# A change to a kernel

A Trainium2 kernel in raw Bass. Each change is traced through the code before it is run; then its result is given, and at the end why.

## The inputs

From the reference program:

~~~python
D_MODEL = 1024
BATCH = 1
SEQ = 256
DEPTH = 2
GRID_W = 64
CTX_LEN = 256
N_MIXERS = 2
EXPAND = 2
D_INNER = EXPAND * D_MODEL
HG_HEAD_DIM = 128
HG_HEADS = D_INNER // HG_HEAD_DIM
HG_CHUNK = 32
N_HG_LAYERS = (DEPTH + 1) // 2
MLA_NOPE_DIM = 128
MLA_ROPE_DIM = 64
MLA_V_DIM = 128
MLA_HEADS = D_INNER // MLA_V_DIM
MLA_Q_RANK = D_MODEL // 4
MLA_KV_RANK = D_MODEL // 8
MLA_SCALE = (MLA_NOPE_DIM + MLA_ROPE_DIM) ** -0.5
N_MLA_LAYERS = DEPTH // 2
ROPE_THETA = 10000.0
ROPE_AXIS_DIM = MLA_ROPE_DIM // 2
Q_BLOCK = 128
NORM_EPS = 1e-6
N_Q_HEADS = 8
N_KV_HEADS = 2
HEAD_DIM = 64
Q_PER_KV = N_Q_HEADS // N_KV_HEADS
ATTN_WIDTH = N_Q_HEADS * HEAD_DIM
KV_WIDTH = N_KV_HEADS * HEAD_DIM
WINDOW = 128
BLOCK = 128
ROPE_BASE = 10000.0
POOL_GROUPS = 4
POOL_GROUP_DIM = 64
POOL_WIDTH = POOL_GROUPS * POOL_GROUP_DIM
POOL_WINDOWS = (2, 4, 8, 16)
FOURIER_GROUPS = 4
FOURIER_GROUP_DIM = 64
FOURIER_WIDTH = FOURIER_GROUPS * FOURIER_GROUP_DIM
N_BRANCHES = 3
D_FF = 2816
def setup_inputs(seed=0):
    out = dict(first_inputs(seed))
    for name, value in second_inputs(seed + 1).items():
        if name != "x":
            out[name + "_2"] = value
    return out
def setup_inputs(seed=0):
    import zlib
    import numpy as np
    out = dict(_drawn_inputs(seed))
    spreads = {}
    factors = {'mla_qa_norm': 2.774,
     'ctx_2': 4.292,
     'norm_mix_2': 8.0,
     'norm_ffn_2': 8.0,
     'attn_sink_2': 8.0,
     'pool_scale_2': 8.0}
    for name, (base, spread) in spreads.items():
        noise = np.random.default_rng([zlib.crc32(name.encode()), seed]).standard_normal(out[name].shape)
        drawn = base * np.exp(spread * noise) if base else spread * noise
        out[name] = __import__('jax').numpy.asarray(drawn.astype(out[name].dtype))
    for name, factor in factors.items():
        out[name] = (out[name] * factor).astype(out[name].dtype)
    return out
~~~

## The kernel

This version passes the check below. Parts that the changes do not touch are left out, as marked.

~~~python
import concourse.bass as bass
from concourse import mybir
from contextlib import ExitStack, contextmanager
import numpy as np
D = 1024
KT = D // 128
CTX = 256
LAT = 256
T = CTX + LAT
NG = T // 128
EPS = 1e-6
HG_HEADS = 16
# ... lines 13 to 17 left out
QB_W = 192
# ... lines 19 to 23 left out
FT = D_FF // 128
# ... lines 25 to 31 left out
def raised(n):
    return n + 1
class Steps:
    def __init__(self, eng, sem):
        self.eng, self.sem, self.n = eng, sem, 0
    def mark(self, ins):
        self.n = self.n + 1
        ins.then_inc(self.sem, 1)
    def settle(self):
        self.eng.wait_ge(self.sem, self.n)
    def link(self, ins):
        self.mark(ins)
        self.settle()
    @contextmanager
    def loop(self, first, end, per):
        base = self.n
        with self.eng.Fori(first, end) as i:
            self.n = base + (i - first) * per
            yield i
            if self.max_of(self.n) != base + (end - 1 - first) * per + per:
                raise ValueError(f"a turn links {self.max_of(self.n) - base - (end - 1 - first) * per} steps")
        self.n = base + (end - first) * per
# ... lines 54 to 60 left out
        self.stages, self.count, self.loads = {}, 0, [0] * len(loaded)
# ... lines 62 to 68 left out
        self.stages[name] = dict(slots=slots, words=words, turns=turns, parts=parts, first=self.count, first_slot=first_slot, at=at,
                                 loads=self.loads[first_slot:first_slot + slots], need=need, total=total, turned=turned)
# ... lines 71 to 80 left out
    def wait_loaded(self, eng, name, j, turn):
        s = self.stages[name]
        eng.wait_ge(self.loaded[s["first_slot"] + j], s["loads"][j] + 16 * s["parts"][j] * (turn + 1))
# ... lines 84 to 104 left out
def build(nc, w, const, out):
    F32, I32 = mybir.dt.float32, mybir.dt.int32
    ALU, ACT, AX = mybir.AluOpType, mybir.ActivationFunctionType, mybir.AxisListType.X
    V, S, PE = nc.vector, nc.scalar, nc.tensor
    ctx = ExitStack()
    with ctx:
        def sb(name, words, dt=F32):
            return ctx.enter_context(nc.sbuf_tensor(name, [128, words], dt))[:, :]
        def sem(name):
            return ctx.enter_context(nc.semaphore(name))
        ps = ctx.enter_context(nc.psum_tensor("ps", [128, 8, 512], F32))[:, :, :]
        STAT = 7
        def view(ap, *dims, at=0):
            return bass.AP(ap.tensor, ap.offset + at, [list(ap.ap[0])] + [list(d) for d in dims])
# ... lines 119 to 121 left out
        hT = sb("hT", KT * T).rearrange("p (k t) -> p k t", k=KT)
# ... lines 123 to 136 left out
        root = sb("root", T)
        sink = sb("sink", 16)
        ARENA = 29100
        arena = sb("arena", ARENA)
# ... lines 141 to 148 left out
        at = Place()
# ... lines 150 to 152 left out
        at = Place()
# ... lines 154 to 175 left out
        at = Place()
# ... lines 177 to 190 left out
        mla_end = at.at
        y_sq = arena[:, 8192:12288].rearrange("p (k t) -> p k t", k=8)
        z_sq = Pm.rearrange("p b t -> p (b t)").rearrange("p (k t) -> p k t", k=8)
        at = Place()
# ... lines 195 to 205 stand in the diff
        nsink = at(16)
        fcs = at(2 * T).rearrange("p (b t) -> p b t", b=2)
        b_tables = at.at
        if mla_end > b_tables:
# ... lines 210 to 212 left out
        amask = at(256).rearrange("p (g t) -> p g t", g=2)
        poolm = at(2 * 4 * 256).rearrange("p (s g t) -> p s g t", s=2, g=4)
        dftm = at(2 * 512).rearrange("p (s t) -> p s t", s=2)
        dftc = at(256).rearrange("p (a t) -> p a t", a=2)
# ... lines 217 to 224 stand in the diff
        hid = at(FT * T).rearrange("p (f t) -> p f t", f=FT)
        acc = at(4 * T).rearrange("p (b t) -> p b t", b=4)
        sgf = at(2 * T).rearrange("p (b t) -> p b t", b=2)
        C_up = [at(2 * T).rearrange("p (m t) -> p m t", m=2)]
        if at.at > b_tables:
            raise ValueError("the tables would be lost")
        at = Place(up_free)
# ... lines 232 to 234 left out
        P1_up = root
        o_out = acc.rearrange("p b t -> p (b t)").rearrange("p (g d) -> p g d", g=2)
        loaded = [sem(f"slot{j}_loaded") for j in range(6)]
        strips_used = sem("strips_used")
        x_loaded, ctx2_loaded, vec_loaded, tab_loaded, msk_loaded = sem("x_loaded"), sem("ctx2_loaded"), sem("vec_loaded"), sem("tab_loaded"), sem("msk_loaded")
        dve_step, act_step, pool_step = sem("dve_step"), sem("act_step"), sem("pool_step")
        vec_turned, vec_ready, x_turned, x_copied = sem("vec_turned"), sem("vec_ready"), sem("x_turned"), sem("x_copied")
        rows_kept, mod_turned, coef_ready = sem("rows_kept"), sem("mod_turned"), sem("coef_ready")
        mod_loaded, mod_used = sem("mod_loaded"), sem("mod_used")
        ada1_loaded, ada1_summed = [sem(f"ada1_loaded{j}") for j in range(4)], sem("ada1_summed")
        sig_c, sil_ready = sem("sig_c"), sem("sil_ready")
        mod_ready = sem("mod_ready")
        quarters_summed, quarters_kept = sem("quarters_summed"), sem("quarters_kept")
        squared, stat_summed, root_ready, normed, h_ready = (
            sem("squared"), sem("stat_summed"), sem("root_ready"), sem("normed"), sem("h_ready"))
        proj_full, act_freed, dve_freed, sig_ready = sem("proj_full"), sem("act_freed"), sem("dve_freed"), sem("sig_ready")
        kc_ready = sem("kc_ready")
        unpacked, moved, lv_full, lv_free, merged = (
            sem("unpacked"), sem("moved"), sem("lv_full"), sem("lv_free"), sem("merged"))
        kt_full, kt_free, st_full, st_ready, o_full, o_squared, ms_full, rt_ready, o_ready = (
            sem("kt_full"), sem("kt_free"), sem("st_full"), sem("st_ready"), sem("o_full"), sem("o_squared"),
            sem("ms_full"), sem("rt_ready"), sem("o_ready"))
        y_kept, x_added, half_full = sem("y_kept"), sem("x_added"), sem("half_full")
        mp_full, mp_act_kept, mp_dve_kept, rot_full, z_signed, z_kept = (
            sem("mp_full"), sem("mp_act_kept"), sem("mp_dve_kept"), sem("rot_full"), sem("z_signed"), sem("z_kept"))
        s_full, s_max, s_exp, p_ready, pt_full, pt_kept, pv_full, pv_kept = (
            sem("s_full"), sem("s_max"), sem("s_exp"), sem("p_ready"), sem("pt_full"), sem("pt_kept"), sem("pv_full"),
            sem("pv_kept"))
# ... lines 263 to 268 stand in the diff
            sem("sums_ready"), sem("first_sums_ready"), sem("turned_ready"), sem("p1_kept"), sem("c_ready"))
        one_full, two_full, five_full, six_full, seven_full = (
            sem("one_full"), sem("two_full"), sem("five_full"), sem("six_full"), sem("seven_full"))
        one_kept, two_kept, five_kept, seven_kept = sem("one_kept"), sem("two_kept"), sem("five_kept"), sem("seven_kept")
        s3_ready, s2_ready, s4_ready, t_ready, u_ready, whole_ready = (
            sem("s3_ready"), sem("s2_ready"), sem("s4_ready"), sem("t_ready"), sem("u_ready"), sem("whole_ready"))
        x_saved, x_back = sem("x_saved"), sem("x_back")
        tap_ready, conv_ready, sf_ready, hid_ready = sem("tap_ready"), sem("conv_ready"), sem("sf_ready"), sem("hid_ready")
        o_turned, out_kept, out_copied, out_stored = sem("o_turned"), sem("out_kept"), sem("out_copied"), sem("out_stored")
        ring = Ring(ring_mem, loaded, strips_used)
# ... lines 279 to 285 left out
        for l in range(2):
            ring.stage(f"in{l}", 5, 2048, 1, [1, 4, 4, 1, 1])
            ring.stage(f"merge{l}", 4, 2048, 4, [1, 1, 1, 4])
# ... lines 289 to 306 left out
        STATS = {"hg_post_a": (4, 0), "mla_pre_a": (5, 0), "hg_post_b": (6, 0), "mla_pre_b": (7, 0),
                 "mix0_a": (0, 0), "mla_post": (6, 0), "mix0_b": (7, 0), "ffn0_a": (0, 0), "ffn0_b": (7, 0), "mix1_a": (4, 0), "mix1_b": (6, 0), "ffn1_a": (0, 0), "ffn1_b": (7, 0),
                 "final_a": (4, 0), "final_b": (5, 0)}
        def stat(name, n):
            bank, col = STATS.get(name, (STAT, 0))
# ... lines 312 to 317 left out
        def norm_scalar(act, name, src, sq, n, between=lambda: None, at=0):
# ... lines 319 to 337 left out
        def whole_tensor(pe, name, n, at=0):
# ... lines 339 to 348 left out
        def norm_vector(dve, st, name, n, at=0):
# ... lines 350 to 353 left out
        def normed_vector(name, src, c0, c1, at=0):
# ... lines 355 to 417 left out
        ada1_mem = arena[:, ada1_at:ada1_at + 8192].rearrange("p (k n) -> p k n", k=8)
# ... lines 419 to 422 left out
        masks_i = masks.bitcast(I32).rearrange("p (l t) -> p l t", l=LEVELS)
        block = ctx.enter_context(nc.Block())
        wk = {n: w[n].rearrange("l (k p) n -> l p k n", p=128) for n in
              ("ada_w", "hg_w_in", "hg_w_out", "mla_w_in", "mla_w_qb", "mla_w_kvb", "mla_w_out", "w_mod_2", "w_in_2",
# ... lines 427 to 432 stand in the diff
            sp.dma_start(x_in[:, 0:2, :], w["ctx"][0].rearrange("(g p) d -> p g d", p=128)).then_inc(x_loaded, 16)
            sp.dma_start(x_in[:, 2:4, :], w["x"][0].rearrange("(g p) d -> p g d", p=128)).then_inc(x_loaded, 16)
            for rows, src in VSRC[1::2]:
                tile_, r0, r1 = rows
                sp.dma_start(v_in[tile_][r0:r1, :], src).then_inc(vec_loaded, 16)
            ring.fill(sp, "ada0", lambda j, t: [(strip("ada0", j, 2), wk["ada_w"][0][:, 2 * j:2 * j + 2, 0:1024])])
            for j in range(4):
                sp.dma_start(ada1_mem[:, 2 * j:2 * j + 2, :], wk["ada_w"][0][:, 2 * j:2 * j + 2, 1024:2048]).then_inc(ada1_loaded[j], 16)
            hg_first = ring.stages["hg_in"]["first"]
            def strip_load(i, j):
                order = HG_FIRST if isinstance(i, int) and i == 0 else HG_ORDER
                sp.dma_start(strip("hg_in", j, 8), wk["hg_w_in"][0][:, :, bass.ds(i * 256 + order[j] * 2048, 256)]
                             ).then_inc(loaded[j], 16)
            def mod_load(i, h):
                name, l, group = mod_tiles(i, h // 2)
                k0 = h % 2 * 4
                sp.dma_start(mod_mem, wk[name][l][:, k0:k0 + 4, bass.ds(group * MOD_COLS, MOD_COLS)]).then_inc(mod_loaded, 16)
            for j in range(4):
                sp.wait_ge(strips_used, ring.stages["hg_in"]["need"][j])
# ... lines 452 to 485 left out
            ring.fill(sp, "mla_z", lambda j, t: [(strip("mla_z", j, 8), mw[:, :, bass.ds(t * 1024 + j * 256 + 448, 256)])])
            def mla_b(j, t):
# ... lines 488 to 491 left out
                for k in range(2):
                    src = wk["mla_w_qb"][0][:, k, bass.ds(pair * (2 * QB_W), 2 * QB_W)].rearrange("p (h c) -> p h c", h=2)
                    out_ += [(nope[:, k], src[:, :, 0:128]), (rope[:, k], src[:, :, 128:192])]
                return out_ + [(ring.slot("mla_b", j)[:, 768:1280], wk["mla_w_kvb"][0][:, 0, bass.ds(pair * (2 * KVB_W), 2 * KVB_W)])]
            ring.fill(sp, "mla_b", mla_b)
            ring.fill(sp, "mla_out", lambda j, t: [(strip("mla_out", j, 16), wk["mla_w_out"][0][:, :, bass.ds(t * 512 + j * 128, 128)])])
            for l in range(2):
                def w_in(j, t):
                    s = strip(f"in{l}", j, 8)
                    if j not in (1, 2):
                        return [(s, wk["w_in_2"][l][:, :, j * 256:j * 256 + 256])]
                    s = s.rearrange("p k (n h c) -> p k n h c", n=2, h=2)
                    return [(s[:, :, n, h, :], wk["w_in_2"][l][:, :, 256 + h * 256 + j * 128 - 128 + n * 64:][:, :, 0:64])
                            for n in range(2) for h in range(2)]
# ... lines 506 to 512 stand in the diff
                    return [(s[0:64, 0:4, :], a[0][:, :, cols]), (s[64:128, 0:4, :], a[1][:, :, cols]),
                            (s[:, 4:6, :], wk["w_br_pool_2"][l][:, :, cols]), (s[:, 6:8, :], wk["w_br_four_2"][l][:, :, cols])]
                ring.fill(sp, f"merge{l}", merge)
                ring.fill(sp, f"out{l}", lambda j, t: [(strip(f"out{l}", j, 8), wk["w_out_2"][l][:, :, j * 256:j * 256 + 256])])
                ring.fill(sp, f"up{l}", lambda j, f: [
                    (strip(f"up{l}", j, 8)[:, :, 0:128], wk["w_up_2"][l][:, :, f * 128:f * 128 + 128]),
                    (strip(f"up{l}", j, 8)[:, :, 128:256], wk["w_up_2"][l][:, :, f * 128 + D_FF:f * 128 + D_FF + 128])])
                ring.fill(sp, f"down{l}", lambda j, t: [(strip(f"down{l}", j, FT), wk["w_down_2"][l][:, :, bass.ds(t * 512 + j * 128, 128)])])
# ... lines 521 to 527 left out
        def strip_used(mm):
            mm.then_inc(strips_used, 1)
# ... lines 530 to 532 left out
        def ada_group_tensor(pe, t):
            for j in range(4):
                if t == 0:
                    ring.wait_loaded(pe, "ada0", j, 0)
                    wj = strip("ada0", j, 2)
                else:
                    pe.wait_ge(ada1_loaded[j], 16)
                    wj = ada1_mem[:, 2 * j:2 * j + 2, :]
# ... lines 541 to 566 left out
        def hg_parts(j):
            wj = strip("hg_in", j, 8)
            return wj[:, 0:4, 0:128], wj[:, 4:8, 0:128], wj[:, 0:4, 128:256], wj[:, 4:8, 128:256]
        def hg_seven_tensor(pe, i, idx):
            j, second = divmod(idx, 2)
            a11, a12, a21, a22 = hg_parts(j)
            one, six = ps[:, 0, 0:256], ps[:, 0, 256:512]
            five, seven = ps[:, 1, 0:256], ps[:, 1, 256:512]
            def product(dst, left, right):
                for k in range(4):
                    mm = PE.matmul(dst, left[:, k, :], right[:, k, :], start=k == 0, stop=k == 3)
                return mm
# ... lines 579 to 603 left out
        def hg_project_tensor(pe, i, idx):
# ... lines 605 to 618 left out
            bank = ps[:, idx % 2, :]
            wj = strip("hg_in", j, 8)
# ... lines 621 to 644 left out
        LV = (3, 4)
        KTB = (2, 5)
        STB = (3, 4, 2)
        OB = (6, 7)
        MSB = (5, 3)
        CHAIN = ((1, 0, 3), (0, 1, 2))
        def hg_scores_tensor(pe, i, term):
# ... lines 652 to 657 left out
            for b in range(2):
                if term:
                    pe.wait_ge(lv_free, i * 16 + 2 * term + b - 1)
                for u in range(4 * b, 4 * b + 4):
                    dst = ps[:, LV[b], (u % 4) * 128:(u % 4) * 128 + 128]
# ... lines 663 to 766 left out
        def wait_strip(eng, name, j, t):
            s = ring.stages[name]
            eng.wait_ge(strips_used, t * s["slots"] + (s["first"] + j + 1))
# ... lines 770 to 917 left out
        def in_tensor(pe, l):
            b = base(l)
            c0 = CTX * l
# ... lines 921 to 923 left out
            wj = strip(name, 0, 8)
# ... lines 925 to 1008 left out
        def attend_tensor(pe, l, between):
# ... lines 1010 to 1025 left out
            for u, (j, g) in enumerate(units):
# ... lines 1027 to 1031 left out
                for h2 in range(2):
                    if u:
                        pe.wait_ge(*((pt_kept, raised(b["unit"] + u)) if h2 == 0 else (k_turned, b["kt"] + u)))
                    for n in range(4):
                        dst = n if g else n % 2 * 2 + n // 2
# ... lines 1037 to 1049 left out
        def branches_tensor(pe, l):
# ... lines 1051 to 1060 left out
            def second(ct):
                for i, s in enumerate(seqs):
                    n = ct * len(seqs) + i
                    pe.wait_ge(br_dve_kept, b["brd"] + (n + 1 if n < 2 else n + 3))
                    dst = ps[:, (7, 4)[ct], s * 256:s * 256 + 256]
                    PE.matmul(dst, dftc[:, 0, :], fcs[:, n % 2, 0:256], start=True, stop=False)
                    PE.matmul(dst, dftc[:, 1, :], fcs[:, n % 2, 256:512], start=False, stop=True).then_inc(br_full, 1)
            second(0)
            for gp in range(2):
# ... lines 1070 to 1115 stand in the diff
                    wj = strip(name, j, 8)
                    for m in range(2):
                        for k in range(8):
                            if part == "_b" and j == 1 and m == 0 and k == 4:
                                whole_tensor(pe, f"ffn{l}_a", hi - lo)
                            if part == "_a" and j == 0 and m == 0:
                                pe.wait_ge(y_ready, raised(8 * l + k + 1))
                            mm = PE.matmul(ps[:, (0 if part == "_a" else 4) + j, m * (hi - lo):(m + 1) * (hi - lo)],
                                           wj[:, k, m * 128:m * 128 + 128], yT[:, k, c0 + lo:c0 + hi], start=k == 0, stop=k == 7)
# ... lines 1125 to 1127 left out
                    strip_used(mm)
                    if j == 0:
                        ffn_norm_tensor(pe, l, "_a")
        def ffn_norm_tensor(pe, l, part):
            _, lo, hi = halves(l)["_a_b".index(part) // 2]
            pe.wait_ge(x_added, x_part(l, "out", part, 1 if part == "_a" else 7))
            quarters_tensor(pe, f"ffn{l}{part}", lambda k: hT[:, k, lo:hi], hi - lo)
        def up_region(f, name, hw):
            bank, part = {"P1": (0, 0), "P6": (0, 1), "P2": (1, 0), "P7": (1, 1), "P4": (2, 0), "P5": (2, 1), "P3": (3, 0)}[name]
            return ps[:, f % 2 * 4 + bank, part * hw:part * hw + hw]
        def up_halves(l):
            (_, a0, a1), (_, b0, b1) = halves(l)
            c0 = CTX * l
            return slice(c0 + a0, c0 + a1), slice(c0 + b0, c0 + b1), a1 - a0
        def up_tensor(pe, l):
            name = f"up{l}"
            a, b, hw = up_halves(l)
            def product(f, which, left, right, ready=None):
                for k in range(4):
                    if ready:
                        ready(k)
                    mm = PE.matmul(up_region(f, which, hw), left[:, k, :], right[:, k, 0:hw], start=k == 0, stop=k == 3)
                return mm
            def plain(f, between=lambda: None):
# ... lines 1152 to 1155 left out
                wj = strip(name, j, 8)
# ... lines 1157 to 1162 left out
            def summed(f):
                wj = strip(name, (f + 2) % 4, 8)
                sums = S_up[:, f % 2]
# ... lines 1166 to 1199 left out
        def down_tensor(pe, l):
            n = T - CTX * l
            name = f"down{l}"
            for j in range(4):
                ring.wait_loaded(pe, name, j, 0)
                wj = strip(name, j, FT)
# ... lines 1206 to 1213 left out
            for part, lo, hi in halves(l):
                for j in range(4):
# ... lines 1216 to 1218 left out
                    wj = strip(name, j, FT)
# ... lines 1220 to 1244 left out
        def _(pe):
# ... lines 1246 to 1255 left out
            for n, rows in enumerate(VROWS):
                bank, col = (6, at_) if n < 5 else (4, 0)
# ... lines 1258 to 1410 left out
        def post_scalar(act, name, first, sq, lo):
            def src(k):
# ... lines 1413 to 1415 left out
        def hg_close_scalar(act):
# ... lines 1417 to 1419 left out
            for h in range(2):
# ... lines 1421 to 1429 left out
                def src(k):
# ... lines 1431 to 1434 left out
        def mla_close_scalar(act):
# ... lines 1436 to 1447 left out
            def src(k):
# ... lines 1449 to 1489 left out
        def in_scalar(act, l):
            b = base(l)
            c0 = CTX * l
# ... lines 1493 to 1500 left out
        def attend_scalar(act, l):
            b = base(l)
            units = att_units(l)
            def exps(u):
# ... lines 1505 to 1509 left out
                for c in range(n):
                    h2, k0 = c * nk // T, c * nk % T
# ... lines 1512 to 1518 left out
            for u, (j, g) in enumerate(units):
# ... lines 1520 to 1524 left out
                S.activation(PTb[:, 0, :], ps[:, 6, :], ACT.Copy).then_inc(pt_kept, 1)
                if u % 2 == 0:
                    act.wait_ge(pt_full, b["ptf"] + 2 * u + 2)
                    S.activation(PTb[:, 1, :], ps[:, 1, :], ACT.Copy).then_inc(k_turned, 1)
# ... lines 1529 to 1531 left out
        def branches_scalar(act, l):
            b = base(l)
            ns = 2 - l
            def four(ct):
                act.wait_ge(br_full, b["br"] + (3 * ns + 2 if ct == 0 else 4 * ns + 4))
                S.activation(brT[:, 6 + ct, l * 256:T], ps[:, (7, 4)[ct], l * 256:T], ACT.Copy).then_inc(br_act_kept, 1)
            four(0)
            for gp in range(2):
                act.wait_ge(br_full, b["br"] + 3 * ns + 2 + gp + 1)
                S.activation(brT[:, 4 + gp, l * 256:T], ps[:, (3, 6)[gp], l * 256:T], ACT.Identity,
                             scale=vecs[:, PSC + 2 * l + gp:PSC + 2 * l + gp + 1]).then_inc(br_act_kept, 1)
# ... lines 1543 to 1554 stand in the diff
        def up_scalar(act, l):
            n = T - CTX * l
            def gate(f):
                act.wait_ge(conv_ready, FT * l + f + 1)
                S.activation(sgf[:, f % 2, 0:n], acc[:, f % 2 * 2 + 1, 0:n], ACT.Sigmoid).then_inc(sf_ready, 1)
            for f in range(FT):
                act.wait_ge(strips_used, ring.stages[f"up{l}"]["first"] + f + 1)
                S.activation(P1_up[:, 0:n // 2], up_region(f, "P1", n // 2), ACT.Copy).then_inc(p1_kept, 1)
                act.wait_ge(c_ready, FT * l + f + 1)
                if f >= 2:
                    act.wait_ge(hid_ready, raised(FT * l + f - 1))
# ... lines 1566 to 1572 left out
        def _(act):
# ... lines 1574 to 1633 left out
            def x_ready(l, name, part, cols):
                def src(k):
# ... lines 1636 to 1638 left out
            for l in range(2):
                c0 = CTX * l
# ... lines 1641 to 1661 left out
        def hg_unpack_vector(dve, st, i):
            first = isinstance(i, int) and i == 0
# ... lines 1664 to 1673 left out
        def hg_scores_vector(dve, st, i, term):
            src = [ps[:, LV[b], :].rearrange("p (u t) -> p u t", u=4) for b in range(2)]
            dst = [A_w[:, 4 * b:4 * b + 4, :] for b in range(2)]
# ... lines 1677 to 1695 left out
        def hg_states_vector(dve, st, i):
            for s in range(3):
                dve.wait_ge(st_full, i * 3 + s + 1)
                for hd in range(2):
                    for d in range(2):
                        src = ps[:, STB[s], (hd * 2 + d) * 128:(hd * 2 + d) * 128 + 128]
                        dst = St[:, d, hd, s, :]
                        if s == 0:
                            ins = V.tensor_copy(dst, src)
                        else:
                            tot = Tw[:, d * PC + (hd * 4 + CHAIN[d][s]) * 128:][:, 0:1]
                            ins = V.scalar_tensor_tensor(dst, St[:, d, hd, s - 1, :], tot, src, ALU.mult, ALU.add)
# ... lines 1708 to 1780 left out
        def hg_mods_vector(dve, i, s_):
            name, l, group = mod_tiles(i, s_)
            dst, bias = mod_target(name, l)
# ... lines 1784 to 1887 left out
        def attend_vector(dve, st, l):
            b = base(l)
            units = att_units(l)
            for u, (j, g) in enumerate(units):
# ... lines 1892 to 1895 left out
                for c in range(n):
                    x = view(sc, (1, nk), at=(u % 2) * 2 * T + c * nk)
                    ins = V.tensor_scalar(x, x, stb[:, u % 2, 4, c:c + 1], None, ALU.mult)
                ins.then_inc(p_ready, 1)
                if u + 2 < len(units):
                    att_top_vector(dve, st, l, u + 2)
                if u % 2:
                    dve.wait_ge(pt_full, b["ptf"] + 2 * u + 2)
                    dve.wait_ge(pv_full, b["pv"] + u)
                    V.tensor_copy(PTb[:, 1, :], ps[:, 1, :]).then_inc(k_turned, 1)
        def branches_vector(dve, l):
            b = base(l)
            ns = 2 - l
            def spectra(n):
# ... lines 1910 to 1912 left out
                V.tensor_copy(fcs[:, n % 2, :], ps[:, 2 + n, :]).then_inc(br_dve_kept, 1)
            for n in range(2):
                spectra(n)
            for gp in range(2):
                dve.wait_ge(br_full, b["br"] + 2 * ns + gp + 1)
# ... lines 1918 to 1937 stand in the diff
        def out_vector(dve, l, part):
            c0 = CTX * l
            h, lo, hi = [(h, lo, hi) for h, (p, lo, hi) in enumerate(halves(l)) if p == part][0]
            for k in range(8):
# ... lines 1942 to 1947 left out
                add_gated(k, ps[:, 4 * h + k // 2, k % 2 * w_:k % 2 * w_ + w_], c0 + lo, mod_b[l][:, 16 + k, c:c + 1]).then_inc(x_added, 1)
        def up_turned_vector(dve, st, l):
            a, b, hw = up_halves(l)
            dve.wait_ge(h_ready, h_end[f"ffn{l}_b"])
            V.tensor_tensor(T_up[:, 0, :, 0:hw], hT[:, 4:8, b], hT[:, 0:4, b], ALU.subtract).then_inc(turned_ready, 1)
            V.tensor_tensor(hT[:, 0:4, b], hT[:, 0:4, b], hT[:, 0:4, a], ALU.subtract).then_inc(turned_ready, 1)
            dve.wait_ge(turned_ready, 4 * l + 2)
            V.tensor_tensor(T_up[:, 1, :, 0:hw], hT[:, 4:8, b], hT[:, 0:4, b], ALU.subtract).then_inc(turned_ready, 1)
            dve.wait_ge(turned_ready, 4 * l + 3)
            V.tensor_tensor(T_up[:, 2, :, 0:hw], hT[:, 4:8, a], T_up[:, 1, :, 0:hw], ALU.subtract).then_inc(turned_ready, 1)
        def up_parts(l, f):
            wj = strip(f"up{l}", (f + 2) % 4, 8)
            return wj[:, 0:4, 0:128], wj[:, 4:8, 0:128], wj[:, 0:4, 128:256], wj[:, 4:8, 128:256]
        def up_vector(dve, st, l):
            n, ns = T - CTX * l, 2 - l
            hw = n // 2
            def gather(f):
                P = lambda which: up_region(f, which, hw)
                U = lambda i: U_up[:, i, 0:hw]
                C = C_up[f % 2]
                dve.wait_ge(strips_used, ring.stages[f"up{l}"]["first"] + f + 1)
                dve.wait_ge(p1_kept, FT * l + f + 1)
                if f >= 2:
                    dve.wait_ge(tap_ready, 2 * (FT * l + f - 1))
                st.mark(V.tensor_tensor(U(0), P1_up[:, 0:hw], P("P6"), ALU.add))
                V.tensor_tensor(C[:, 0, 0:hw], P1_up[:, 0:hw], P("P2"), ALU.add)
                st.settle()
                st.mark(V.tensor_tensor(U(1), U(0), P("P7"), ALU.add))
                st.mark(V.tensor_tensor(U(2), U(0), P("P5"), ALU.add))
                st.settle()
                V.tensor_tensor(C[:, 1, 0:n].rearrange("p (s t) -> p s t", s=2), view(U(1), (0, 2), (1, hw)),
                                ps[:, f % 2 * 4 + 2, 0:n].rearrange("p (s t) -> p s t", s=2), ALU.add)
                V.tensor_tensor(C[:, 0, hw:n], U(2), P("P3"), ALU.add).then_inc(c_ready, 1)
            def conv(f):
                dve.wait_ge(tap_ready, 2 * (FT * l + f + 1))
                dve.wait_ge(c_ready, FT * l + f + 1)
                for k, (d0, s0) in ((0, (1, 0)), (2, (0, 1))):
                    for part in range(2):
                        dst = view(acc, (256, ns), (1, 255), at=(f % 2 * 2 + part) * T + d0)
                        src = C_up[f % 2][:, part, 0:n].rearrange("p (s t) -> p s t", s=ns)[:, :, s0:s0 + 255]
                        ins = V.scalar_tensor_tensor(dst, src, tap(l, k, f, part), dst, ALU.mult, ALU.add)
# ... lines 1989 to 1997 left out
            def first_sums(f):
                a11, _, a21, a22 = up_parts(l, f)
                sums = S_up[:, f % 2]
# ... lines 2001 to 2013 left out
        def down_first_vector(dve, l):
            for j in range(4):
                wait_strip(dve, f"down{l}", j, 0)
                for c in range(l, 2):
                    ins = add_gated(j, ps[:, j, (c - l) * 256:(c - l) * 256 + 256], c * 256, mod_b[l][:, 40 + j, c:c + 1])
                ins.then_inc(x_added, 1)
        def down_vector(dve, l, part):
            c0 = CTX * l
# ... lines 2022 to 2030 left out
        def _(dve):
# ... lines 2032 to 2122 left out
            dve.wait_ge(x_added, 24)
            normed_vector("mix0_b", lambda k: xT[:, k, CTX:T], CTX, T, at=CTX)
            for l in range(2):
# ... lines 2126 to 2131 stand in the diff
                modulate_coef(st, mod_b[l][:, 32:40, :], vecs[:, FFN + 8 * l:FFN + 8 * l + 8])
                for part, lo, hi in halves(l):
                    out_vector(dve, l, part)
                    norm_vector(dve, st, f"ffn{l}{part}", hi - lo, at=lo)
                    normed_vector(f"ffn{l}{part}", lambda k: xT[:, k, c0 + lo:c0 + hi], c0 + lo, c0 + hi, at=lo)
# ... lines 2137 to 2142 left out
                for c, (part, lo, hi) in enumerate(halves(l)):
# ... lines 2144 to 2160 left out
        def _(pool):
# ... lines 2162 to 2164 left out
            with pool.Fori(1, PAIRS) as i:
                for j in range(4):
                    a11, a12, _, _ = hg_parts(j)
                    pool.wait_ge(s3_ready, nth(i, j))
                    pool.wait_ge(one_kept, nth(i, j))
                    nc.gpsimd.tensor_tensor(a11, S1_hg, a11, ALU.subtract).then_inc(s2_ready, 1)
                    pool.wait_ge(two_kept, nth(i, j))
                    pool.wait_ge(s2_ready, nth(i, j))
                    nc.gpsimd.tensor_tensor(a12, a12, a11, ALU.subtract).then_inc(s4_ready, 1)
                move_pool(pool, i)
            pool.wait_ge(o_ready, raised(2 * PAIRS))
            pool.dma_start(ctx2_in, w["ctx_2"][0].rearrange("(g p) d -> p g d", p=128)).then_inc(ctx2_loaded, 16)
            nc.gpsimd.memset(poolw, 0.0).then_inc(pool_step, 1)
            for dst, name in ((cosb, "cosb"), (sinb, "sinb"), (rotb, "rotb"), (cosm, "cosm"), (sinm, "sinm"), (rotm, "rotm"),
                              (amask, "amask"), (poolm, "poolm"), (dftm, "dftm"), (dftc, "dftc")):
                pool.dma_start(dst, const[name]).then_inc(tab_loaded, 16)
            pool.wait_ge(pool_step, 1)
            for l in range(2):
                for g in range(4):
                    e = g % 2 * 64
                    pool.dma_start(poolw[e:e + 64, l, g // 2, e:e + 64], w["pool_w_2"][l, g]).then_inc(tab_loaded, 16)
            steps = Steps(pool, pool_step)
# ... lines 2187 to 2192 stand in the diff
                    ring.wait_loaded(pool, f"up{l}", j, t)
                    sums = S_up[:, f % 2]
                    a11, a12, a21, a22 = up_parts(l, f)
                    if f >= 2:
                        pool.wait_ge(first_sums_ready, (FT - 2) * l + f - 1)
                    else:
                        steps.mark(G.tensor_tensor(sums[:, 0], a21, a22, ALU.add))
                        G.tensor_tensor(sums[:, 2], a11, a21, ALU.subtract)
                        steps.settle()
                    steps.link(G.tensor_tensor(sums[:, 1], sums[:, 0], a11, ALU.subtract))
                    G.tensor_tensor(sums[:, 3], a12, sums[:, 1], ALU.subtract).then_inc(sums_ready, 1)
# ... lines 2204 to 2273 left out
~~~

## The check

Each version is built for the chip and then run in the instruction-level simulator with its race detector on. The run must end, and the outputs must be finite and agree with the reference within bounds. A version can fail by a data race, a semaphore race, a deadlock, NaN or inf, wrong values, a read of memory that it has not written, or a refusal by the build. The simulator fills memory that was never written with NaN and refuses most reads of bytes that still belong to an earlier tile.

## Change 1, to the kernel above

~~~diff
--- before.py
+++ after.py
@@ -195,11 +195,14 @@
         brT = at(8 * T).rearrange("p (k t) -> p k t", k=8)
         yT = at(8 * T).rearrange("p (k t) -> p k t", k=8)
         q_raw = yT[:, 0:4, :]
+        k_at = at.at
         kb = at(T)
         k_rot = at(LAT)
         vb = at(NG * 128).rearrange("p (g c) -> p g c", g=NG)
+        u_at = at.at
         ub = at(NG * 256).rearrange("p (g c) -> p g c", g=NG)
         fb = at(NG * 256).rearrange("p (g c) -> p g c", g=NG)
+        sc_at = at.at
         sc = at(4 * T).rearrange("p (u h t) -> p u h t", u=2, h=2)
         PTb = at(2 * T).rearrange("p (h t) -> p h t", h=2)
         stb = at(40).rearrange("p (u n c) -> p u n c", u=2, n=5)
@@ -217,8 +220,13 @@
         poolw = at(512).rearrange("p (l a t) -> p l a t", l=2, a=2)
         pooled_at = at.at
         pooled = at(2 * T).rearrange("p (b t) -> p b t", b=2)
-        gts = at(3 * T).rearrange("p (b t) -> p b t", b=3)
-        brg = at(3 * T).rearrange("p (b t) -> p b t", b=3)
+        T_mg = at(3 * 4 * 256).rearrange("p (s k t) -> p s k t", s=3, k=4)
+        S_mg = [at(4 * 512).rearrange("p (s k n) -> p s k n", s=4, k=4),
+                arena[:, u_at:u_at + 4 * 512].rearrange("p (s k n) -> p s k n", s=4, k=4)]
+        U_mg = arena[:, k_at:k_at + 3 * 256].rearrange("p (s t) -> p s t", s=3)
+        G_mg = [arena[:, sc_at + b * 2 * T:sc_at + (b + 1) * 2 * T].rearrange("p (m t) -> p m t", m=2) for b in range(2)]
+        Y_mg = PTb
+        P1_mg = root
         up_free = pooled_at
         ctx2_in = view(pooled, (D, 2), (1, D))
         at = Place()
@@ -263,6 +271,8 @@
         in_full, in_act_kept, in_dve_kept, qj_ready, k_turned = (
             sem("in_full"), sem("in_act_kept"), sem("in_dve_kept"), sem("qj_ready"), sem("k_turned"))
         br_full, br_act_kept, br_dve_kept = sem("br_full"), sem("br_act_kept"), sem("br_dve_kept")
+        mg_turned, mg_first_sums, mg_sums, mg_one_kept, mg_gathered = (
+            sem("mg_turned"), sem("mg_first_sums"), sem("mg_sums"), sem("mg_one_kept"), sem("mg_gathered"))
         mg_full, gates_ready, mg_read, y_ready, out_full = (
             sem("mg_full"), sem("gates_ready"), sem("mg_read"), sem("y_ready"), sem("out_full"))
         sums_ready, first_sums_ready, turned_ready, p1_kept, c_ready = (
@@ -427,6 +437,7 @@
                "w_br_pool_2", "w_br_four_2", "w_out_2", "w_up_2", "w_down_2")}
         def strip(name, j, k):
             return ring.slot(name, j).rearrange("p (k n) -> p k n", k=k)
+        MG_ORDER = (1, 2, 0)
         HG_FIRST, HG_ORDER = (2, 3, 0, 4, 1), (2, 4, 0, 3, 1)
         @block.sync
         def _(sp):
@@ -506,7 +517,7 @@
                 ring.fill(sp, f"in{l}", w_in)
                 def merge(j, t):
                     if j < 3:
-                        return [(strip(f"merge{l}", j, 8), wk["w_in_2"][l][:, :, bass.ds(t * 256 + (1280 + j * 1024), 256)])]
+                        return [(strip(f"merge{l}", j, 8), wk["w_in_2"][l][:, :, bass.ds(t * 256 + (1280 + MG_ORDER[j] * 1024), 256)])]
                     s = strip(f"merge{l}", 3, 8)
                     cols = bass.ds(t * 256, 256)
                     a = w["w_br_attn_2"][l].rearrange("(h j p) n -> h p j n", h=2, p=64)
@@ -1070,46 +1081,71 @@
                 pe.wait_ge(br_dve_kept, b["brd"] + 3 + gp)
                 PE.matmul(ps[:, (3, 6)[gp], l * 256:512], poolw[:, l, gp, :], pooled[:, gp, l * 256:512], start=True, stop=True).then_inc(br_full, 1)
             second(1)
+        MS = 12
+        def mg_bank(i):
+            return 6 if i == 1 else 4
+        def mg_parts(l, s):
+            wj = strip(f"merge{l}", s % 3, 8)
+            return wj[:, 0:4, 0:128], wj[:, 4:8, 0:128], wj[:, 0:4, 128:256], wj[:, 4:8, 128:256]
+        def mg_region(l, s, name, hw):
+            if l == 0:
+                bank, part = {"P1": (0, 0), "P6": (0, 1), "P2": (1, 0), "P7": (1, 1), "P4": (2, 0), "P5": (2, 1), "P3": (3, 0)}[name]
+            else:
+                bank, part = {"P1": (0, 0), "P6": (0, 1), "P2": (0, 2), "P7": (0, 3), "P4": (1, 0), "P5": (1, 1), "P3": (1, 2)}[name]
+                bank = bank + s % 2 * 2
+            return ps[:, bank, part * hw:part * hw + hw]
+        def mg_pair(l, s, n):
+            bank = 2 if l == 0 else s % 2 * 2 + 1
+            return ps[:, bank, 0:n].rearrange("p (s t) -> p s t", s=2)
         def merge_tensor(pe, l):
             b = base(l)
             n, c0 = T - CTX * l, CTX * l
             name = f"merge{l}"
+            a, b_, hw = up_halves(l)
             pe.wait_ge(pv_kept, raised(b["pvk"] + 4))
-            with pe.Fori(0, 4) as t:
+            def product(s, which, left, right):
+                for k in range(4):
+                    mm = PE.matmul(mg_region(l, s, which, hw), left[:, k, :], right[:, k, 0:hw], start=k == 0, stop=k == 3)
+                return mm
+            for s in range(MS):
+                t, i = divmod(s, 3)
+                ring.wait_loaded(pe, name, i, t)
+                a11, a12, _, a22 = mg_parts(l, s)
+                sums = S_mg[s % 2]
+                if s == 0:
+                    pe.wait_ge(br_dve_kept, 6 + 4 * l)
+                    pe.wait_ge(br_act_kept, 4 * (l + 1))
+                elif l == 0 or s >= 2:
+                    pe.wait_ge(mg_gathered, MS * l + (s if l == 0 else s - 1))
+                product(s, "P1", a11, hT[:, 0:4, a])
+                product(s, "P2", a12, hT[:, 4:8, a])
+                if s == 0:
+                    pe.wait_ge(mg_turned, 4 * l + 4)
+                product(s, "P4", a22, T_mg[:, 2])
+                pe.wait_ge(mg_first_sums, MS * l + s + 1)
+                product(s, "P7", sums[:, 2], T_mg[:, 0])
+                product(s, "P5", sums[:, 0], hT[:, 0:4, b_])
+                pe.wait_ge(mg_sums, MS * l + s + 1)
+                product(s, "P6", sums[:, 1], T_mg[:, 1])
+                strip_used(product(s, "P3", sums[:, 3], hT[:, 4:8, b_]))
+                if i == 0:
+                    ring.wait_loaded(pe, name, 3, t)
+                if s >= (2, 3, 1)[i]:
+                    pe.wait_ge(mg_read, raised(MS * l + s - (1, 2, 0)[i]))
+                wj = strip(name, 3, 8)
+                k0, k1 = ((4, 6), (6, 8), (0, 4))[i]
                 for m in range(2):
-                    for j in range(3):
-                        if m == 0:
-                            ring.wait_loaded(pe, name, j, t)
-                        if j == 0:
-                            pe.wait_ge(gates_ready, raised(t * 6 + (3 * m + 24 * l)))
-                        wj = strip(name, j, 8)
-                        for k in range(8):
-                            mm = PE.matmul(ps[:, j, 0:n], wj[:, k, m * 128:m * 128 + 128], hT[:, k, c0:T], start=k == 0, stop=k == 7)
-                        if m == 0:
-                            mm.then_inc(mg_full, 1)
-                        else:
-                            strip_used(mm)
-                    if m == 0:
-                        ring.wait_loaded(pe, name, 3, t)
-                        pe.wait_ge(br_act_kept, b["bract"] + 4)
-                    pe.wait_ge(mg_read, raised(t * 2 + (m + 8 * l)))
-                    wj = strip(name, 3, 8)
-                    for j, (k0, k1) in enumerate(((0, 4), (4, 6), (6, 8))):
-                        for k in range(k0, k1):
-                            mm = PE.matmul(ps[:, 3 + j, 0:n], wj[:, k, m * 128:m * 128 + 128], brT[:, k, c0:T],
-                                           start=k == k0, stop=k == k1 - 1)
-                        if j < 2 or m == 0:
-                            mm.then_inc(mg_full, 1)
-                strip_used(mm)
-        def wait_merge(eng, l, t, m, bank):
-            if m == 1 and bank in (0, 1, 2, 5):
-                wait_strip(eng, f"merge{l}", min(bank, 3), t)
-            else:
-                eng.wait_ge(mg_full, t * 8 + (32 * l + (4 if m else 1) + bank))
+                    for k in range(k0, k1):
+                        mm = PE.matmul(ps[:, mg_bank(i) + m, 0:n], wj[:, k, m * 128:m * 128 + 128], brT[:, k, c0:T],
+                                       start=k == k0, stop=k == k1 - 1)
+                if i < 2:
+                    mm.then_inc(mg_full, 1)
+                else:
+                    strip_used(mm)
         def out_tensor(pe, l):
             c0 = CTX * l
             name = f"out{l}"
-            pe.wait_ge(gates_ready, raised(24 * l + 24))
+            pe.wait_ge(mg_gathered, MS * (l + 1))
             for part, lo, hi in halves(l):
                 for j in range(4):
                     ring.wait_loaded(pe, name, j, 0)
@@ -1543,12 +1579,13 @@
             four(1)
         def merge_scalar(act, l):
             n = T - CTX * l
-            with act.Fori(0, 4) as t:
-                for m in range(2):
-                    act.wait_ge(mg_read, raised(t * 2 + (m + 8 * l)))
-                    for j in range(3):
-                        wait_merge(act, l, t, m, j)
-                        S.activation(gts[:, j, 0:n], ps[:, j, 0:n], ACT.Sigmoid).then_inc(gates_ready, 1)
+            hw = n // 2
+            for s in range(MS):
+                t, i = divmod(s, 3)
+                wait_strip(act, f"merge{l}", i, t)
+                S.activation(P1_mg[:, 0:hw], mg_region(l, s, "P1", hw), ACT.Copy).then_inc(mg_one_kept, 1)
+                act.wait_ge(mg_gathered, MS * l + s + 1)
+                S.activation(G_mg[s % 2][:, :, 0:n], G_mg[s % 2][:, :, 0:n], ACT.Sigmoid).then_inc(gates_ready, 1)
         def tap(l, k, f, part):
             at_ = f + CONV + (l * 3 + k) * 44 + part * FT
             return vecs[:, at_:at_ + 1]
@@ -1918,20 +1955,64 @@
                 V.tensor_copy(pooled[:, gp, l * 256:T], ps[:, (1, 6)[gp], l * 256:T]).then_inc(br_dve_kept, 1)
             for n in range(2, 2 * ns):
                 spectra(n)
+        def mg_first_vector(dve, l, s):
+            a11, _, a21, a22 = mg_parts(l, s)
+            ring.wait_loaded(dve, f"merge{l}", s % 3, s // 3)
+            if s >= 2:
+                wait_strip(dve, f"merge{l}", (s - 2) % 3, (s - 2) // 3)
+            V.tensor_tensor(S_mg[s % 2][:, 0], a21, a22, ALU.add)
+            V.tensor_tensor(S_mg[s % 2][:, 2], a11, a21, ALU.subtract).then_inc(mg_first_sums, 1)
         def merge_vector(dve, st, l):
             n, c0 = T - CTX * l, CTX * l
-            with st.loop(0, 4, 2) as t:
+            hw = n // 2
+            def gather(s):
+                P = lambda which: mg_region(l, s, which, hw)
+                U = lambda i: U_mg[:, i, 0:hw]
+                C = G_mg[s % 2]
+                wait_strip(dve, f"merge{l}", s % 3, s // 3)
+                dve.wait_ge(mg_one_kept, MS * l + s + 1)
+                if s >= 2:
+                    dve.wait_ge(mg_read, raised(MS * l + s - 1))
+                if s >= 1:
+                    dve.wait_ge(mg_gathered, MS * l + s)
+                st.mark(V.tensor_tensor(U(0), P1_mg[:, 0:hw], P("P6"), ALU.add))
+                V.tensor_tensor(C[:, 0, 0:hw], P1_mg[:, 0:hw], P("P2"), ALU.add)
+                st.settle()
+                st.mark(V.tensor_tensor(U(1), U(0), P("P7"), ALU.add))
+                st.mark(V.tensor_tensor(U(2), U(0), P("P5"), ALU.add))
+                st.settle()
+                V.tensor_tensor(C[:, 1, 0:n].rearrange("p (s t) -> p s t", s=2), view(U(1), (0, 2), (1, hw)), mg_pair(l, s, n), ALU.add)
+                V.tensor_tensor(C[:, 0, hw:n], U(2), P("P3"), ALU.add).then_inc(mg_gathered, 1)
+            def blend(s):
+                t, i = divmod(s, 3)
+                dve.wait_ge(gates_ready, raised(MS * l + s + 1))
+                if i < 2:
+                    dve.wait_ge(mg_full, 8 * l + 2 * t + i + 1)
+                else:
+                    wait_strip(dve, f"merge{l}", 3, t)
+                bank = mg_bank(i)
+                src = ps[:, bank:bank + 2, 0:n]
+                dst = yT[:, 2 * t:2 * t + 2, c0:T]
+                if i == 0:
+                    V.tensor_tensor(dst, src, G_mg[s % 2][:, :, 0:n], ALU.mult).then_inc(mg_read, 1)
+                    return
+                if i == 2:
+                    st.settle()
+                V.tensor_tensor(Y_mg[:, :, 0:n], src, G_mg[s % 2][:, :, 0:n], ALU.mult).then_inc(mg_read, 1)
+                dve.wait_ge(mg_read, raised(MS * l + s + 1))
+                if i == 1:
+                    st.mark(V.tensor_tensor(dst, dst, Y_mg[:, :, 0:n], ALU.add))
+                    return
                 for m in range(2):
-                    M = t * 2 + m
-                    dve.wait_ge(y_ready, raised(M + 8 * l))
-                    for j in range(3):
-                        dve.wait_ge(gates_ready, raised(M * 3 + (24 * l + j + 1)))
-                        wait_merge(dve, l, t, m, 3 + j)
-                        ins = V.tensor_tensor(brg[:, j, 0:n], ps[:, 3 + j, 0:n], gts[:, j, 0:n], ALU.mult)
-                    ins.then_inc(mg_read, 1)
-                    dve.wait_ge(mg_read, raised(M + (8 * l + 1)))
-                    st.link(V.tensor_tensor(brg[:, 0, 0:n], brg[:, 0, 0:n], brg[:, 1, 0:n], ALU.add))
-                    V.tensor_tensor(view(yT, (1, n), at=M * T + c0), brg[:, 0, 0:n], brg[:, 2, 0:n], ALU.add).then_inc(y_ready, 1)
+                    V.tensor_tensor(dst[:, m], dst[:, m], Y_mg[:, m, 0:n], ALU.add).then_inc(y_ready, 1)
+            mg_first_vector(dve, l, 1)
+            for s in range(MS):
+                gather(s)
+                if s + 2 < MS:
+                    mg_first_vector(dve, l, s + 2)
+                if s >= 3 and s % 3 == 1:
+                    dve.wait_ge(y_ready, raised(8 * l + 2 * (s // 3)))
+                blend(s)
         def add_gated(k, src, col, gate):
             x = view(xT, (1, src.shape[-1]), at=k * T + col)
             return V.scalar_tensor_tensor(x, src, gate, x, ALU.mult, ALU.add)
@@ -2126,6 +2207,7 @@
                 c0 = CTX * l
                 in_vector(dve, st, l)
                 attend_vector(dve, st, l)
+                mg_first_vector(dve, l, 0)
                 branches_vector(dve, l)
                 merge_vector(dve, st, l)
                 dve.wait_ge(h_ready, h_end[f"mix{l}_b"])
@@ -2187,6 +2269,21 @@
             steps.n = 1
             G = nc.gpsimd
             for l in range(2):
+                a, b, hw = up_halves(l)
+                h_rest, h_top = hT[:, 4:8, b], hT[:, 0:4, b]
+                pool.wait_ge(strips_used, ring.stages[f"in{l}"]["first"] + 5)
+                G.tensor_tensor(T_mg[:, 0, :, 0:hw], h_rest, h_top, ALU.subtract).then_inc(mg_turned, 1)
+                G.tensor_tensor(h_top, h_top, hT[:, 0:4, a], ALU.subtract).then_inc(mg_turned, 1)
+                pool.wait_ge(mg_turned, 4 * l + 2)
+                G.tensor_tensor(T_mg[:, 1, :, 0:hw], h_rest, h_top, ALU.subtract).then_inc(mg_turned, 1)
+                pool.wait_ge(mg_turned, 4 * l + 3)
+                G.tensor_tensor(T_mg[:, 2, :, 0:hw], hT[:, 4:8, a], T_mg[:, 1, :, 0:hw], ALU.subtract).then_inc(mg_turned, 1)
+                for s in range(MS):
+                    a11, a12, _, _ = mg_parts(l, s)
+                    sums = S_mg[s % 2]
+                    pool.wait_ge(mg_first_sums, MS * l + s + 1)
+                    steps.link(G.tensor_tensor(sums[:, 1], sums[:, 0], a11, ALU.subtract))
+                    G.tensor_tensor(sums[:, 3], a12, sums[:, 1], ALU.subtract).then_inc(mg_sums, 1)
                 pool.wait_ge(y_ready, raised(8 * l + 8))
                 for f in range(FT):
                     t, j = f // 4, (f + 2) % 4
~~~

### Trace

1. Hunks, in order.
 - Layout: names `k_at`, `u_at`, `sc_at`.
 - Layout: `gts`/`brg` go. `T_mg` and `S_mg[0]` take new space. `S_mg[1]` lies over `ub`/`fb`, `U_mg` over `kb`/`k_rot`, `G_mg` over `sc`, `Y_mg` over `PTb`, `P1_mg` over `root`.
 - Five semaphores: `mg_turned`, `mg_first_sums`, `mg_sums`, `mg_one_kept`, `mg_gathered`.
 - `MG_ORDER` and the merge strip load order.
 - `merge_tensor`: 12 steps of seven products in banks 0-3, branch products in banks 4-7, new waits. `wait_merge` goes.
 - `out_tensor`: waits on `mg_gathered`.
 - `merge_scalar`: P1 copy and one sigmoid per step.
 - `merge_vector`: first sums, gather, blend.
 - DVE main: `mg_first_vector(dve, l, 0)` before the branches.
 - Pool: turned `hT` sums and weight sums.

2. Space. The old tail after `pooled` was 1536 + 1536 = 3072 words; the new one is 3072 + 2048 = 5120, so 2048 words are added. The total cannot be formed because lines 210 to 212 are left out. The up stage starts from the same `up_free` and holds `T_up` and two sets of `S_up` of like shape, so no shortage shows in the printed lines.

3. Is the product identity right? Blocks: a11, a12 feed output rows m=0; a21, a22 feed m=1. `sums[0]`=a21+a22, `sums[1]`=`sums[0]`-a11, `sums[2]`=a11-a21, `sums[3]`=a12-`sums[1]`. In the moving operand, `T_mg[0]`=B22-B12, `h_top`=B12-B11, `T_mg[1]`=B22-`h_top`, `T_mg[2]`=B21-`T_mg[1]`. This is the Winograd form with P4 negated. Gather forms C11=P1+P2, C12=P1+P6+P5+P3, C21=P1+P6+P7+P4, C22=P1+P6+P7+P5. The values agree.

4. Weight order. `MG_ORDER = (1, 2, 0)` pairs gates 1, 2, 0 with k ranges `((4, 6), (6, 8), (0, 4))`, as before for j=1, 2, 0. This closes.

5. Can Pool overwrite `hT[:, 0:4, b]` while PE still reads it? `pool.wait_ge(strips_used, ring.stages[f"in{l}"]["first"] + 5)` comes after all five in-strips. PE reads the changed half only after `pe.wait_ge(mg_turned, 4 * l + 4)`, which needs all four increments. The dependent Pool steps wait at 4l+2 and 4l+3, as the Trainium skill's GPSIMD page demands where cores depend on earlier output. No Pool operand is in PSUM. `ctx2_in` spans 2048 words, `pooled` plus the first 1024 of `T_mg`; its contents have become `xT` before in0 can run, so that closes.

6. Aliases. `S_mg[1]` is first written by `mg_first_vector(dve, l, 1)` after `branches_vector`, whose `br_full` waits follow PE's reads of `ub` and `fb`. `U_mg`, `G_mg` and `Y_mg` come later still, after attention. Reuse of `S_mg[s % 2]` waits through `wait_strip(... (s - 2) % 3 ...)`, placed after P6 and P3 of s-2. `P1_mg` is rewritten only after ACT's wait on `mg_gathered` s+1. These close.

7. Product banks. l=0: PE at s waits `mg_gathered` ≥ s before rewriting banks 0-3, so gather s-1 has read them. l=1: banks alternate by s%2 and the wait is 12 + s - 1, covering gather s-2. At s=0 the thresholds 6+4l (6, then 10) and 4(l+1) match 6+4 DVE and 4+4 ACT branch increments. This closes.

8. Branch banks. `mg_bank(i)` returns `6 if i == 1 else 4`. With `bank + m`, i=0 and i=2 use banks 4 and 5, while i=1 uses 6 and 7. For step s the last user of the same banks is therefore: i=0, step s-1 (the previous i=2); i=1, step s-3; i=2, step s-2. The reader is `blend`, with one `mg_read` increment per step. Blend k being finished means raised(12l + k + 1).

9. The waits: `if s >= (2, 3, 1)[i]: pe.wait_ge(mg_read, raised(MS * l + s - (1, 2, 0)[i]))`.
 - s=2, i=2: raised(2), blends 0 and 1 done. Banks 4, 5 were last read by blend 0: covered, with slack.
 - s=3, i=0: raised(2), again blends 0 and 1 only. Banks 4, 5 were last written at s=2 and are read by blend 2: not covered; raised(3) would be needed.
 - s=4, i=1: raised(2), blends 0 and 1; banks 6, 7 were used by blend 1: covered.
 - s=6, i=0: raised(5), blends 0 to 4; blend 5 is not covered. s=9: raised(8), blend 8 not covered.

10. Does another wait order PE at s=3 after blend 2? `mg_gathered` ≥ 3 comes from the end of `gather(2)`, which precedes `blend(2)` on DVE. `mg_first_sums` ≥ 4 comes from `mg_first_vector(dve, l, 3)`, issued after `gather(1)` and before `blend(1)`. `mg_sums` ≥ 4 follows from that on Pool. `ring.wait_loaded(pe, name, 3, 1)` depends on a load that waits on `strips_used`, which only PE raises. PE does not wait on `gates_ready` or `y_ready` inside the step. None carries blend 2.

11. What can then happen? `blend(2)` must wait for ACT's sigmoid of step 2 and for `wait_strip(dve, ..., 3, 0)`, then read `ps[:, 4:6, 0:n]`. PE at s=3 is free to issue the `start=True` matmul into bank 4 once strip 3 of turn 1 has landed. The load and 28 product matmuls may put the read first in time, but no semaphore does. The Trainium skill's PSUM page says hardware does not arbitrate two engines on one bank and quadrant, and asks for a semaphore guard by bank. The pair also conflicts in data: overwriting products not yet multiplied.

12. Deadlock? i=2 waits for blend s-1; at s=2, `blend(1)` needs `mg_full` from PE's s=1 and gate 1, both earlier. `mg_first_vector` for 3 needs slot 0, turn 1, freed at s=0. Slot 3, turn 1 needs the branch of s=2, before any load queued behind it is required. No cycle appears. Initial raises of `mg_read`, `gates_ready` and `y_ready` stand in left-out lines; the old `raised(0)` waits require them.

13. Blend's own hazards. `Y_mg` rewritten at i=2 follows `st.settle()`; at the next i=1 it follows `dve.wait_ge(y_ready, raised(8 * l + 2 * (s // 3)))`. `mg_full` counts 8l+2t+i+1 match two increments per turn. These close.

14. Weighing. Values, counts and aliases hold. The one fault is the pairing of `(2, 3, 1)`/`(1, 2, 0)` with `mg_bank`: at s=3, 6 and 9 PE rewrites banks 4 and 5 with nothing ordering it after the preceding blend. The missing order holds on every schedule, whether or not the accesses overlap in time. The forecast is that the race detector reports a PE write against a DVE read of bank 4 or 5, first at step 3 of layer 0.

Verdict before the run: it fails with a data race (chance of passing: 7 in 100).

### Result

The version failed with a data race.

~~~text
PsumBankConflict: PSUM bank conflict (core 0): PE WRITE(ps) and the earlier DVE READ(ps) both use PSUM bank 4, partitions 0-31, and nothing orders them: the earlier instruction is DVE instruction #1205 and engine PE is only synchronized with DVE instructions through #1202.
Prior Instruction I-11170 : DVE TensorTensor wait:S[dve_step]>=318 out=[dt.float32@arena_set+13568:[[29100, 128], [1, 1024]]] in=[dt.float32@ps_set+2048:[[4096, 128], [1, 1024]], dt.float32@arena_set+11520:[[29100, 128], [1, 1024]]] op=AluOpType.mult  update:S[mg_read]++1
Current Instruction I-3873 :  PE Matmult wait:S[mg_read]>=3 out=[dt.float32@ps_set+2048:[[4096, 128], [1, 512]]] in=[dt.float32@arena_set+2048:[[29100, 128], [1, 512]], dt.float32@ring_mem_set+7168:[[12288, 128], [1, 128]]] start_tensor_calc=True stop_tensor_calc=False tile_size=(128, 128) tile_position=(0, 0) 
~~~

## Trying a fix

Steps 8 to 11 found this fault. The current instruction is PE's matmul into bank 4 at step 3 of layer 0, waiting `mg_read` >= 3, which is `raised(2)`. The earlier one is DVE #1205, the multiply of `blend(2)`; PE is synchronized only through #1202. For i=0 the subtrahend must be 0.

~~~diff
--- before.py
+++ after.py
@@ -1132,5 +1132,5 @@
                     ring.wait_loaded(pe, name, 3, t)
                 if s >= (2, 3, 1)[i]:
-                    pe.wait_ge(mg_read, raised(MS * l + s - (1, 2, 0)[i]))
+                    pe.wait_ge(mg_read, raised(MS * l + s - (0, 2, 0)[i]))
                 wj = strip(name, 3, 8)
                 k0, k1 = ((4, 6), (6, 8), (0, 4))[i]
~~~

At steps 3, 6 and 9 of both layers PE now waits for `raised(MS * l + s)`, which includes the blend of step s-1, the last reader of banks 4 and 5. That blend needs only products and strips PE has already released, so no cycle appears. The waits for i=1 and i=2 already suffice. The remaining risk is a later fault hidden by the first, in the sums, the aliases or layer 1; the recount found none. Chance of passing: 80 in 100.

The patched version passed the check.

The run confirms that i=0 waiting for `raised(MS * l + s)` cures the race; the patched version was not run on a chip. It gives up the overlap of the i=0 branch products with the preceding blend. The i=2 wait, kept from the change, stays one blend stricter than its banks need. The forecast's "needs only products and strips PE has already released" is false: `blend(2)` also needs ACT's sigmoid and the strip load that `mg_first_vector(4)` awaits.

## Why change 1 failed

The rule comes from the Trainium skill's PSUM page: accesses by different engines to one bank and quadrant must be ordered by a semaphore. Before the change, `pe.wait_ge(mg_read, raised(t * 2 + (m + 8 * l)))` stood ahead of each set of branch products and waited for every earlier multiply.

By that page a run on the chip can go wrong too: an overlap raises an error and spoils data, and an early matmul replaces products not yet read.

The trace in hindsight. The forecast before the first run was right. Steps 9 and 10 decided it, and both hold.

Step 5 is false where it says "as the Trainium skill's GPSIMD page demands where cores depend on earlier output". The page's condition is partitions that a different core wrote; these Pool operands all use the same partitions from start 0.

Steps that rested on left-out lines include 2 (space and the `S_up` shapes), 5 (`ctx2_in` already consumed), 6 (PE's reads of `ub` and `fb`), 10 (what the ring's loads wait on) and 12 (the initial raises). The patched version keeps those parts, so its pass settles the doubts about space, values and deadlock for the check.

To carry over. When a change shares PSUM banks between rotating step kinds, work out for each kind which earlier step last read its banks, and check that its wait count covers that step's read.
